# A change to a kernel

A Trainium2 kernel in raw Bass. Each change is traced through the code before it is run; then its result is given, and at the end why.

## The inputs

From the reference program:

~~~python
D_MODEL = 1024
BATCH = 1
SEQ = 256
DEPTH = 2
GRID_W = 64
CTX_LEN = 256
HEAD_DIM = 64
N_SLOTS = D_MODEL // HEAD_DIM
CONV_CH = D_MODEL // 2
CONV_W = 3
NA_HEADS = N_SLOTS // 2
NA_ROWS = 8
NA_COLS = 16
SWA_HEADS = N_SLOTS // 2
SWA_KV_HEADS = max(1, SWA_HEADS // 4)
SWA_WINDOW = 128
BLOCK = 128
DIFF_HEADS = N_SLOTS // 4
D_FF = 256 * math.ceil(8 * D_MODEL / 3 / 256)
N_EXPERTS = 8
TOP_K = 2
D_FF_EXPERT = D_FF // 2
ROPE_THETA = 10000.0
EPS = 1e-6
NEG = -1e30
N_EVEN = (DEPTH + 1) // 2
N_ODD = DEPTH // 2
NA_W = NA_HEADS * HEAD_DIM
EV_Q = 3 * CONV_CH + NA_W
EV_KV = 2 * NA_W
EV_OUT = CONV_CH + NA_W
C_Q = SWA_HEADS * HEAD_DIM
C_KV = SWA_KV_HEADS * HEAD_DIM
D_QK = DIFF_HEADS * 2 * HEAD_DIM
D_V = DIFF_HEADS * 2 * HEAD_DIM
OD_Q = C_Q + D_QK
OD_KV = 2 * C_KV + D_QK + D_V
OD_OUT = C_Q + D_V
NORM_EPS = 1e-6
D_FF_2 = 2816
CONV_CH_2 = 1024
CONV_WIDTH = 31
SSM_D_INNER = 1024
SSM_HEAD_DIM = 64
SSM_HEADS = SSM_D_INNER // SSM_HEAD_DIM
SSM_GROUPS = 2
def setup_inputs(seed=0):
    out = dict(first_inputs(seed))
    for name, value in second_inputs(seed + 1).items():
        if name != "x":
            out[name + "_2"] = value
    return out
def setup_inputs(seed=0):
    import zlib
    import numpy as np
    out = dict(_drawn_inputs(seed))
    spreads = {}
    factors = {'ev_q_g': 8.0,
     'ev_k_g': 8.0,
     'ev_rpb': 8.0,
     'od_cq_g': 8.0,
     'od_ck_g': 8.0,
     'od_sink': 8.0,
     'od_dq_g': 6.592,
     'od_dk_g': 3.808,
     'od_lam_q1': 2.892,
     'od_lam_k2': 4.086,
     'od_subln_g': 3.364,
     'conv_dw_b_2': 2.708,
     'conv_ln_b_2': 5.211,
     'ssm_conv_b_2': 3.173}
    for name, (base, spread) in spreads.items():
        noise = np.random.default_rng([zlib.crc32(name.encode()), seed]).standard_normal(out[name].shape)
        drawn = base * np.exp(spread * noise) if base else spread * noise
        out[name] = jnp.asarray(drawn.astype(out[name].dtype))
    for name, factor in factors.items():
        out[name] = (out[name] * factor).astype(out[name].dtype)
    return out
~~~

## The kernel

This version passes the check below. Parts that the changes do not touch are left out, as marked.

~~~python
from contextlib import ExitStack
import concourse.bass as bass
from concourse import mybir
import numpy as np
F32 = mybir.dt.float32
F32R = mybir.dt.float32r
ACT = mybir.ActivationFunctionType
ALU = mybir.AluOpType
AX = mybir.AxisListType
P = 128
TOK = 256
NT = TOK // P
D = 1024
KD = D // P
N = 512
HD = 64
RAWS = 4
EPS = 1e-6
LAM_INIT = 0.8 - 0.6 * float(np.exp(-0.3))
FF = 2816
FE = 1408
EXPERTS = 8
HYB = 4624
TAPS = 31
SSM_H = 16
STOP = 99
# ... lines 27 to 29 left out
        self.turn = None
        self.per = 0
    def at(self, ahead=0):
        if self.turn is None:
            return self.n + ahead
        return self.turn * self.per + (self.n + ahead)
# ... lines 36 to 39 left out
class Turns:
    def __init__(self, turn, times, counts):
        self.times = times
        self.start = [(c, c.n, per) for c, per in counts]
        for c, per in counts:
            c.turn, c.per = turn, per
    def end(self):
        for c, n, per in self.start:
            assert c.n == n + per, (c.n, n, per)
            c.turn, c.n = None, n + per * self.times
class Chain:
    def __init__(self, eng, sem, plan, key):
        self.eng, self.sem, self.plan, self.key, self.n = eng, sem, plan, key, 0
    def put(self, ins, name=None):
        ins.then_inc(self.sem, 1)
        self.n += 1
        for each in name if isinstance(name, tuple) else (name,):
            if each:
                self.plan["new"][each] = (self.key, self.n)
        return ins
    def link(self, ins, name=None):
        self.put(ins, name)
        self.eng.wait_ge(self.sem, self.n)
def constants():
    i = np.arange(P)
    ident = np.eye(P)
    upto = (i[:, None] <= i[None, :]) * 1.0
    after = (i[:, None] > i[None, :]) * 1.0
    pick = np.zeros((P, 2))
    pick[[0, 2, 4], 0] = 1
    pick[[1, 3, 4], 1] = 1
    lat = np.repeat(pick[:, 0:1], P, 1)
# ... lines 72 to 78 stand in the diff
    c0 = np.clip(col - 8, 0, 64 - 16)
    near = np.where((kcol >= c0[..., None]) & (kcol < c0[..., None] + 16), 0.0, -1e30)
# ... lines 81 to 96 left out
def program(nc, a, out, plan):
    plan["new"] = {}
    old = plan["old"]
    ctx = ExitStack()
    sems = {}
    def sem(name):
        if name not in sems:
            sems[name] = ctx.enter_context(nc.semaphore(name))
        return sems[name]
    def sb(name, shape, dt=F32):
        return ctx.enter_context(nc.sbuf_tensor(name, shape, dt))
# ... lines 108 to 110 left out
    raw = [sb(f"raw{i}", [P, 4, N]) for i in range(RAWS)]
    whi = [sb(f"whi{i}", [P, 2, N], F32R) for i in range(4)]
    wlo = [sb(f"wlo{i}", [P, 2, N], F32R) for i in range(4)]
    xhi = sb("xhi", [P, KD, TOK], F32R)
    xlo = sb("xlo", [P, KD, TOK], F32R)
# ... lines 116 to 126 stand in the diff
    ss = sb("ss", [P, 96])
    negm = sb("negm", [P, 64])
    den = sb("den", [P, 64])
    mhalf = sb("mhalf", [P, 96])
    seed = sb("seed", [P, 2])
    logits = sb("logits", [P, NT, EXPERTS])
    rank = sb("rank", [P, NT, EXPERTS])
    gate = sb("gate", [P, NT, EXPERTS])
    dtraw = sb("dtraw", [P, NT, SSM_H])
    ones = sb("ones", [P, P])
# ... lines 137 to 139 left out
    cmp = sb("cmp", [P, EXPERTS * EXPERTS])
    cmp2 = sb("cmp2", [P, EXPERTS * EXPERTS])
# ... lines 142 to 144 left out
    def region(prefix, **parts):
        inner = ExitStack()
        got = {}
        for name, (shape, dt) in parts.items():
            got[name] = inner.enter_context(nc.sbuf_tensor(f"{prefix}_{name}", shape, dt))
        inner.close()
        layouts.append(got)
        return got
# ... lines 153 to 165 left out
    R_G = region("g", p=([P, NT, HYB], F32), pad=([P, 12, TOK + 3], F32), xc=([P, 12, TOK], F32),
# ... lines 167 to 172 stand in the diff
                 one=([P, P], F32R))
    psum = [ctx.enter_context(nc.psum_tensor(f"bank{i}", [P, N], F32)) for i in range(8)]
    G, U, O, T = psum[0:2], psum[2:4], psum[4:6], psum[6:8]
# ... lines 176 to 198 left out
    class Load:
        def __init__(self, eng):
            self.eng, self.r = eng, Count()
        def unit(self, src, kt, n):
            slot = self.r.n % RAWS
            if self.r.n >= RAWS:
                self.eng.wait_ge(sem("w_lo"), twice(self.r, 2 - 2 * RAWS))
            to = raw[slot][:, 0:3:2, 0:n] if kt == 2 else raw[slot][:, 0:kt, 0:n]
            self.eng.dma_start(to, src).then_inc(sem(f"raw_in{slot}"), 16)
            self.r.n += 1
# ... lines 209 to 211 left out
    class Split:
        def __init__(self, eng, high):
            self.eng, self.high = eng, high
            self.r = Count()
# ... lines 216 to 227 stand in the diff
                    if self.r.turn is not None:
                        v = self.r.turn * (16 * self.r.per // RAWS) + v
# ... lines 230 to 254 stand in the diff
                self.r.n += 1
    class Use:
# ... lines 257 to 259 left out
        def unit(self, xh, xl, k0, kt, n, banks, start, stop):
# ... lines 261 to 263 left out
                self.eng.wait_ge(sem("w_lo"), twice(self.r, j + 1))
# ... lines 265 to 282 left out
    FFN_SEMS = ("silu_done", "product_ready", "turned", "turned_hi", "turned_lo", "y_done")
# ... lines 284 to 293 stand in the diff
    def load_ffn(ld, w1, w3, w2, f):
        ws = widths(f)
        def pair(c0, n):
            for w in (w1, w3):
                ld.columns(w, D, c0, n)
# ... lines 299 to 319 left out
        def counts(self, per, pairs, ys):
            c = [(self.s.r, per), (self.pairs, pairs), (self.ys, ys)]
            if isinstance(self.s, Split):
                c.append((self.s.used, per))
            return c
    class FfnPe(Ffn):
        def turn_over(self, n):
            self.eng.wait_ge(sem("product_ready"), self.pairs.at(0))
            self.eng.wait_ge(sem("turned_lo"), self.pairs.at(-1))
            for f in range(n // P):
                for t in range(NT):
                    c = (f % 2) * TOK + t * P
                    ins = nc.tensor.transpose(T[f // 2][:, c:c + P], hs[:, t, f * P:f * P + P], ident)
            ins.then_inc(sem("turned"), 1)
        def pair(self, n, former):
            self.eng.wait_ge(sem("silu_done"), self.pairs.at(0))
            self.s.unit(xhi, xlo, 0, 4, n, G, True, False)
            if former:
                self.turn_over(former)
            self.s.unit(xhi, xlo, 4, 4, n, G, False, True)
            self.eng.wait_ge(sem("product_ready"), self.pairs.at(0))
            self.eng.wait_ge(sem("y_done"), self.ys.at(0))
            self.s.unit(xhi, xlo, 0, 4, n, U, True, False)
            self.s.unit(xhi, xlo, 4, 4, n, U, False, True)
            self.pairs.n += 1
# ... lines 345 to 348 left out
                self.eng.wait_ge(sem("y_done"), self.ys.at(0))
                if c == 1:
                    self.eng.wait_ge(sem("product_ready"), self.pairs.at(0))
                for n, (k0, kt) in enumerate(spans(f // P)):
                    if c == 0:
                        self.eng.wait_ge(sem("turned_lo"), self.pairs.at(0 if k0 + kt > last_tile else -1))
# ... lines 355 to 358 left out
    class FfnAct(Ffn):
        def turned_hi(self, n, tile):
            def work():
                self.eng.wait_ge(sem("turned"), self.pairs.at(0))
                if not isinstance(tile, int):
                    self.eng.wait_ge(sem("turned"), 1)
                for b in range(0, n, TOK):
                    k = min(2, (n - b) // P)
                    at = slice(tile + b // P, tile + b // P + k) if isinstance(tile, int) \
                        else bass.ds(tile + b // P, k)
                    ins = nc.scalar.activation(hhi[:, at, :].rearrange("p k t -> p (k t)"),
                                               T[b // TOK][:, 0:k * TOK], ACT.Copy)
                ins.then_inc(sem("turned_hi"), 1)
            return work
        def pair(self, n, former, tile):
            def silu():
                self.eng.wait_ge(sem("product_ready"), self.pairs.at(0))
                for t in range(NT):
                    ins = nc.scalar.activation(sg[:, t, 0:n], G[t][:, 0:n], ACT.Silu)
                ins.then_inc(sem("silu_done"), 1)
            self.s.step(self.turned_hi(former, tile) if former else None)
            self.s.step(silu)
            self.s.step()
            self.s.step()
            self.pairs.n += 1
        def down(self, f, post=None):
            ws = widths(f)
            last = len(spans(f // P)) - 1
            for c, banks in enumerate((O, U)):
                for n, _ in enumerate(spans(f // P)):
                    self.s.step(self.turned_hi(ws[-1], (len(ws) - 1) * 4) if c == n == 0
                                else (lambda: post(c, banks)) if post and n == last else None)
            self.ys.n += 2
    class FfnDve(Ffn):
        def turned_lo(self, n, tile):
            def work():
                self.eng.wait_ge(sem("turned_hi"), self.pairs.at(0))
                for b in range(0, n, TOK):
                    k = min(2, (n - b) // P)
                    at = slice(tile + b // P, tile + b // P + k) if isinstance(tile, int) \
                        else bass.ds(tile + b // P, k)
                    flat = "p k t -> p (k t)"
                    ins = nc.vector.tensor_tensor(hlo[:, at, :].rearrange(flat), T[b // TOK][:, 0:k * TOK],
# ... lines 402 to 424 stand in the diff
                def half_of_y():
                    if post:
# ... lines 427 to 437 stand in the diff
                                else half_of_y if n == last else None)
            self.ys.n += 2
    def dense(side, post=None):
# ... lines 441 to 443 left out
        with side.eng.Fori(1, full) as i:
            turns = Turns(i - 1, full - 1, side.counts(PER_PAIR, 1, 0))
            side.pair(*((N, N) if pe else (N, N, (i - 1) * 4)))
            turns.end()
# ... lines 448 to 467 stand in the diff
            self.chain = Chain(eng, sem(f"{key}_done"), plan, key)
            self.put, self.link = self.chain.put, self.chain.link
            self.outs = Count()
        def after(self, *names):
            for name in names:
                if plan["dry"]:
                    continue
                key, n = old[name]
                self.eng.wait_ge(sem(f"{key}_done"), n)
    def project_load(ld, w, k, cols_, first=0, extra=None):
# ... lines 478 to 481 left out
    def project_pe(e, s, xs, cols_, tag, extra=None):
        for c in range(0, cols_, N):
            n = min(N, cols_ - c)
            if e.outs.n >= 3:
                e.eng.wait_ge(sem("out_done"), e.outs.n - 2)
# ... lines 487 to 495 left out
    def project_act(e, s, k, cols_, to, extra=None, post=None):
# ... lines 497 to 538 left out
    xf = y[:, :, :].rearrange("p t d -> p (t d)").rearrange("p (k c) -> p k c", k=KD)
# ... lines 540 to 542 left out
        pairs = [G, U, O]
# ... lines 544 to 546 left out
        banks = norm_banks(e, tag[:3] == "in_")
# ... lines 548 to 557 left out
    def norm_dve(e, src, tag, to=None):
# ... lines 559 to 572 left out
        banks = norm_banks(e, tag[:3] == "in_")
# ... lines 574 to 582 left out
                    e.put(ins, f"{tag}:xT{b}")
# ... lines 584 to 596 stand in the diff
        else:
            e.link(nc.vector.tensor_copy(seed[:, 1:2], seed[:, 0:1]))
# ... lines 599 to 605 stand in the diff
    srow, ssig, mr = (R_S[n] for n in ("srow", "ssig", "mr"))
# ... lines 607 to 610 left out
    def setup_pool(e):
# ... lines 612 to 614 left out
        for tile, row, src in prm_src:
            side_load(e, params[row:row + src.shape[0], tile, :], src, "params")
# ... lines 617 to 622 stand in the diff
        e.put(nc.tensor.transpose(psum[4][:, 0:16], srow[0:16, :], ident[0:16, 0:16]), "scol")
# ... lines 624 to 667 left out
        for g, part in enumerate((2, 5)):
# ... lines 669 to 672 left out
        bank = (G, U, O)[e.outs.n % 3][0]
        for k0 in (0, 4):
# ... lines 675 to 683 left out
        e.eng.wait_ge(sem("y_done"), ffn.ys.n)
        for _ in EARLY:
# ... lines 686 to 698 left out
        bank = (G, U, O)[e.outs.n % 3][0]
        part, c0 = c // 2, c * N % D
        to = {0: mr[0:4, c0:c0 + N], 1: mr[0:4, D + c0:D + c0 + N], 2: gates[0:4, 0, c0:c0 + N],
              3: late_rows[0:4, c0:c0 + N], 4: late_rows[0:4, D + c0:D + c0 + N],
              5: gates[0:4, 1, c0:c0 + N]}[part]
# ... lines 704 to 725 left out
        for _ in EARLY:
# ... lines 727 to 739 left out
    SC, PT = psum[0:2], psum[2:4]
# ... lines 741 to 743 left out
        last = len(items)
# ... lines 745 to 812 left out
    def over(col_ap, heads, width):
        return col_ap.rearrange("p (h o) -> p h o", o=1).broadcast_to([P, heads, width])
# ... lines 815 to 874 left out
        both = p_e[:, st, t, 1536:2560].rearrange("p (a h d) -> p a h d", a=2, d=HD)
# ... lines 876 to 974 left out
    def heads_out_act(e, tag, first=4, scale=1.0):
# ... lines 976 to 1044 left out
        part, c = src[:, t, hd * HD:(hd + n) * HD], root_at(src, t, hd)
        e.link(nc.vector.tensor_tensor(by_head(part), by_head(part), over(ss[:, c:c + n], n, HD), ALU.mult))
    def odd_gain_dve(e, src, hd, n, t, name=None):
        part, g0 = src[:, t, hd * HD:(hd + n) * HD], gain_at(src, hd)
# ... lines 1049 to 1051 left out
        part = src[:, t, hd * HD:(hd + n) * HD]
# ... lines 1053 to 1055 left out
        part = src[:, t, hd * HD:(hd + n) * HD]
# ... lines 1057 to 1123 left out
    def window_sinks_dve(e, base):
        e.eng.wait_ge(sem("exp_done"), base + 16)
        e.eng.wait_ge(sem("max_done"), base + 16)
# ... lines 1127 to 1134 left out
    def diff_out_dve(e, base):
        e.eng.wait_ge(sem("out_ready"), base + 16)
        e.eng.wait_ge(sem("exp_done"), base + 16)
# ... lines 1138 to 1153 left out
        e.after("subln:root")
# ... lines 1155 to 1182 stand in the diff
        e.link(nc.vector.tensor_tensor(vtop[:, 6:8], vtop[:, 4:6], vtop[:, 2:4], ALU.mult))
        for t in range(NT):
            e.link(nc.vector.tensor_scalar(gate[:, t, :], rank[:, t, :], 0.0, vtop[:, 4 + t:5 + t], ALU.is_equal,
                                           ALU.mult))
# ... lines 1187 to 1195 stand in the diff
                e.after(f"{tag}:y{c}")
            at = 84 + 2 * t + c
# ... lines 1198 to 1234 left out
    def conf_pool(e, dep):
# ... lines 1236 to 1242 stand in the diff
        if k % 2:
# ... lines 1244 to 1295 left out
        for half in range(2):
# ... lines 1297 to 1328 left out
        for pair in (DVE_TILES,):
# ... lines 1330 to 1345 left out
        for half in range(2):
# ... lines 1347 to 1387 left out
        e.link(nc.scalar.activation(ABS, ABS, ACT.Exp, scale=-1.0))
        e.link(nc.scalar.activation(ABS, ABS, ACT.Ln, bias=onec[:, 0:1]))
# ... lines 1390 to 1488 left out
        step = lambda ap: ap.rearrange("p (o h) -> p o h", o=1).broadcast_to([P, NT, SSM_H])
# ... lines 1490 to 1493 left out
        e.link(nc.vector.scalar_tensor_tensor(out=DT.rearrange("p t h -> p (t h)"), in0=DT.rearrange("p t h -> p (t h)"),
                                              scalar=0.0, in1=ABS.rearrange("p t h -> p (t h)"),
                                              op0=ALU.max, op1=ALU.add))
# ... lines 1497 to 1660 left out
    with ctx:
        block = ctx.enter_context(nc.Block())
        @block.sync
        def _(sp):
# ... lines 1665 to 1673 left out
            if on(3):
                mod_load(ld, 1, EARLY)
                for st, (n, first) in enumerate(((OW, 0), (OW - OQ, OQ))):
# ... lines 1677 to 1688 stand in the diff
                project_load(ld, a["hyb_w_out_2"][0], 2 * D, D)
# ... lines 1690 to 1699 left out
            if not plan["dry"]:
                key, n = old["final"]
                sp.wait_ge(sem("dve_done"), n)
            sp.dma_start(out[0].rearrange("(t p) d -> p t d", p=P), h[:, :, :]).then_inc(sem("stored"), 16)
            sp.wait_ge(sem("stored"), 16)
# ... lines 1705 to 1744 left out
        def _(act):
# ... lines 1746 to 1776 left out
            if on(3):
# ... lines 1778 to 1790 left out
                heads_out_act(e, "att_w", 0)
# ... lines 1792 to 1802 stand in the diff
                norm_act(e, h, "in_h", lambda k: gain_b2(0, 2)[:, k:k + 1], None, "ra0:h")
# ... lines 1804 to 1824 left out
        def _(dve):
# ... lines 1826 to 1858 left out
            if on(3):
# ... lines 1860 to 1868 left out
                e.eng.wait_ge(sem("out_done"), e.outs.n)
# ... lines 1870 to 1875 left out
                        cut_x(e, "cat_o", ((i - 4) // 2,), lambda b: f"att_w:oT{b}")
# ... lines 1877 to 1889 stand in the diff
                e.eng.wait_ge(sem("y_done"), f.ys.n)
# ... lines 1891 to 1894 left out
                e.eng.wait_ge(sem("out_done"), e.outs.n)
# ... lines 1896 to 1900 left out
            if on(6):
                for i, tag in enumerate(("a1", "b0")):
                    norm_dve(e, h, tag)
                    dense(f, lambda c, banks: post_gain_dve(e, "r" + tag, 2 + i, c, banks))
                    e.eng.wait_ge(sem("y_done"), f.ys.n)
# ... lines 1906 to 1919 left out
                e.eng.wait_ge(sem("y_done"), f.ys.n)
# ... lines 1921 to 1923 left out
        def _(pe):
# ... lines 1925 to 1927 left out
            pe.sem_inc(sem("turned"), 1)
# ... lines 1929 to 1954 left out
            if on(3):
# ... lines 1956 to 1966 left out
                project_pe(e, s, [(xhi, xlo, KD)], D, "out_o")
# ... lines 1968 to 1977 stand in the diff
                dense(f)
# ... lines 1979 to 1982 left out
                e.eng.wait_ge(sem("out_done"), e.outs.n)
# ... lines 1984 to 2010 left out
    rows, width = TOK // 64, 64
# ... lines 2012 to 2024 left out
    plan = {"old": {}, "dry": True, "stop": STOP}
    build(plan)
    plan = {"old": plan["new"], "dry": False, "stop": STOP}
# ... lines 2028 to 2030 left out
~~~

## The check

Each version is built for the chip and then run in the instruction-level simulator with its race detector on. The run must end, and the outputs must be finite and agree with the reference within bounds. A version can fail by a data race, a semaphore race, a deadlock, NaN or inf, wrong values, a read of memory that it has not written, or a refusal by the build. The simulator fills memory that was never written with NaN and refuses most reads of bytes that still belong to an earlier tile.

## Change 1, to the kernel above

~~~diff
--- before.py
+++ after.py
@@ -72,7 +72,8 @@
     ctx = np.repeat(pick[:, 1:2], P, 1)
     e = np.arange(EXPERTS)
     before = np.broadcast_to((e[None, :] < e[:, None]).reshape(1, -1) * 1.0, (P, EXPERTS * EXPERTS))
-    base = np.concatenate([ident, upto, after, lat, ctx, before, pick], 1)
+    iota = np.broadcast_to(np.arange(TOK + 1) * 1.0, (P, TOK + 1))
+    base = np.concatenate([ident, upto, after, lat, ctx, before, pick, iota], 1)
     tok = np.arange(TOK).reshape(NT, P).T
     key = np.arange(TOK)
     col, kcol = tok % 64, key % 64
@@ -116,11 +117,12 @@
     tmp = sb("tmp", [P, NT, D])
     gates = sb("gates", [P, 2, D])
     spad = sb("spad", [P, KD, P], F32R)
-    kb = sb("kb", [P, 5 * P + 64 + 2])
+    kb = sb("kb", [P, 5 * P + 64 + 2 + TOK + 1])
     ident, upto, after = kb[:, 0:P], kb[:, P:2 * P], kb[:, 2 * P:3 * P]
     pick_lat, pick_ctx = kb[:, 3 * P:4 * P], kb[:, 4 * P:5 * P]
     before = kb[:, 5 * P:5 * P + 64]
     pick = kb[:, 5 * P + 64:5 * P + 66]
+    from0, from1 = kb[:, 5 * P + 66:5 * P + 66 + TOK], kb[:, 5 * P + 67:5 * P + 67 + TOK]
     cols = sb("cols", [P, 5, P])
     mod = sb("mod", [P, 4, KD, 2])
     scal = sb("scal", [P, 2, KD, 2])
@@ -167,6 +169,13 @@
                  a1=([P, 2, 4, P], F32), dt=([P, 6, NT, SSM_H], F32), row=([P, 3, SSM_H], F32),
                  dec=([P, 2, SSM_H], F32))
     R_G2 = region("g2", p=([P, NT, HYB], F32), x2hi=([P, KD, TOK], F32R), x2lo=([P, KD, TOK], F32R))
+    FT = FE // P
+    R_M = region("m", hhi=([P, FT, TOK], F32R), hlo=([P, FT, TOK], F32R), xmhi=([P, NT, D], F32R),
+                 xmlo=([P, NT, D], F32R), ohi=([P, NT, D], F32R), olo=([P, NT, D], F32R),
+                 sel=([P, NT, TOK], F32R), selT=([P, 2, NT, TOK], F32R), mask=([P, NT, EXPERTS], F32),
+                 kept=([P, NT, EXPERTS], F32), turn=([P, EXPERTS], F32), order=([P, EXPERTS * EXPERTS], F32),
+                 slot=([P, NT, EXPERTS], F32), weight=([P, NT, EXPERTS], F32), share=([P, NT], F32),
+                 ids=([P, EXPERTS], mybir.dt.int32))
     QKV = 4608
     R_A = region("a", p=([P, NT, QKV], F32), qT=([P, 12, TOK], F32), kT=([P, 12, TOK], F32),
                  dist=([P, NT, TOK], F32R), dil=([P, 3, NT, TOK], F32R), slope=([P, 8, P], F32R),
@@ -216,12 +225,17 @@
             self.used = Count()
             self.total = old.get("units", (0, 10 ** 6))[1]
             self.beside, self.steps = None, 0
+            self.shapes, self.until = {}, None
         def with_(self, beside):
             self.beside, self.steps = beside, 0
         def half(self, j):
             if self.r.turn is None and self.r.n >= self.total:
                 return
             slot, s = self.r.n % RAWS, (2 * self.r.n + j) % 4
+            rows, n = 2, N
+            if self.r.turn is None and self.r.n in self.shapes:
+                rows, n = self.shapes[self.r.n][j], self.shapes[self.r.n][2]
+            part, whole = raw[slot][:, 2 * j:2 * j + rows, 0:n], whi[s][:, 0:rows, 0:n]
             if self.high:
                 if j == 0:
                     v = 16 * (self.r.n // RAWS + 1)
@@ -230,25 +244,27 @@
                     self.eng.wait_ge(sem(f"raw_in{slot}"), v)
                 if 2 * self.r.n + j >= 4:
                     self.eng.wait_ge(sem("w_used"), twice(self.r, j - 3))
-                nc.scalar.activation(whi[s][:, :, :], raw[slot][:, 2 * j:2 * j + 2, :], ACT.Copy)\
-                    .then_inc(sem("w_hi"), 1)
+                nc.scalar.activation(whole, part, ACT.Copy).then_inc(sem("w_hi"), 1)
             else:
                 self.eng.wait_ge(sem("w_hi"), twice(self.r, j + 1))
-                nc.vector.tensor_tensor(wlo[s][:, :, :], raw[slot][:, 2 * j:2 * j + 2, :],
-                                        whi[s][:, :, :].bitcast(F32), ALU.subtract)\
+                nc.vector.tensor_tensor(wlo[s][:, 0:rows, 0:n], part, whole.bitcast(F32), ALU.subtract)\
                     .then_inc(sem("w_lo"), 1)
         def step(self, between=None):
-            self.half(0)
+            ahead = self.until is None or self.r.n < self.until
+            if ahead:
+                self.half(0)
             self.used.n += 1
             if between:
                 self.eng.wait_ge(sem("w_used"), twice(self.used, 0))
                 between()
-            self.half(1)
-            self.r.n += 1
+            if ahead:
+                self.half(1)
+                self.r.n += 1
             if self.beside:
                 self.beside(self.steps)
                 self.steps += 1
         def first(self):
+            self.until = None
             for _ in range(2):
                 self.half(0)
                 self.half(1)
@@ -284,10 +300,9 @@
     def widths(f):
         return [N] * (f // N) + ([f % N] if f % N else [])
     def spans(k):
-        step = 3 if k == FE // P else 4
-        return [(k0, min(step, k - k0)) for k0 in range(0, k, step)]
-    PER_PAIR, PER_EXPERT = 4, 4 * len(widths(FE)) + 2 * len(spans(FE // P))
-    assert PER_EXPERT % RAWS == 0 and PER_PAIR % RAWS == 0
+        return [(k0, min(4, k - k0)) for k0 in range(0, k, 4)]
+    PER_PAIR = 4
+    assert PER_PAIR % RAWS == 0
     hs = tmp[:, :, N:2 * N]
     sg = tmp[:, :, 0:N]
     hhi, hlo = R_F["hhi"], R_F["hlo"]
@@ -402,23 +417,18 @@
                                                   hhi[:, at, :].bitcast(F32).rearrange(flat), ALU.subtract)
                 ins.then_inc(sem("turned_lo"), 1)
             return work
-        def pair(self, n, former, tile, gate_of=None):
+        def pair(self, n, former, tile):
             def product():
                 self.eng.wait_ge(sem("silu_done"), self.pairs.at(1))
                 for t in range(NT):
-                    if gate_of is None:
-                        ins = nc.vector.tensor_tensor(hs[:, t, 0:n], sg[:, t, 0:n], U[t][:, 0:n], ALU.mult)
-                    else:
-                        ins = nc.vector.scalar_tensor_tensor(
-                            out=hs[:, t, 0:n], in0=sg[:, t, 0:n], scalar=gate[:, t, bass.ds(gate_of, 1)],
-                            in1=U[t][:, 0:n], op0=ALU.mult, op1=ALU.mult)
+                    ins = nc.vector.tensor_tensor(hs[:, t, 0:n], sg[:, t, 0:n], U[t][:, 0:n], ALU.mult)
                 ins.then_inc(sem("product_ready"), 1)
             self.s.step(self.turned_lo(former, tile) if former else None)
             self.s.step()
             self.s.step()
             self.s.step(product)
             self.pairs.n += 1
-        def down(self, f, add, post=None):
+        def down(self, f, post=None):
             ws = widths(f)
             last = len(spans(f // P)) - 1
             for c, banks in enumerate((O, U)):
@@ -427,11 +437,7 @@
                         post(c, banks).then_inc(sem("y_done"), 1)
                         return
                     for t in range(NT):
-                        part = y[:, t, c * N:c * N + N]
-                        if add:
-                            ins = nc.vector.tensor_tensor(part, part, banks[t][:, :], ALU.add)
-                        else:
-                            ins = nc.vector.tensor_copy(part, banks[t][:, :])
+                        ins = nc.vector.tensor_copy(y[:, t, c * N:c * N + N], banks[t][:, :])
                     ins.then_inc(sem("y_done"), 1)
                 for n, _ in enumerate(spans(f // P)):
                     self.s.step(self.turned_lo(ws[-1], (len(ws) - 1) * 4) if c == n == 0
@@ -448,20 +454,8 @@
         side.pair(*((FF % N, N) if pe else (FF % N, N, (full - 1) * 4)))
         if pe:
             side.down(FF)
-        elif isinstance(side, FfnDve):
-            side.down(FF, False, post)
         else:
             side.down(FF, post)
-    def experts(side):
-        pe, dve = isinstance(side, FfnPe), isinstance(side, FfnDve)
-        with side.eng.Fori(0, EXPERTS) as e:
-            turns = Turns(e, EXPERTS, side.counts(PER_EXPERT, len(widths(FE)), 2))
-            former = None
-            for j, n in enumerate(widths(FE)):
-                side.pair(*((n, former) if pe else (n, former, 4 * (j - 1)) + ((e,) if dve else ())))
-                former = n
-            side.down(*((FE, True) if dve else (FE,)))
-            turns.end()
     class Engine:
         def __init__(self, eng, key):
             self.eng, self.key = eng, key
@@ -584,13 +578,14 @@
     def follow(e, s, tag, pairs=4):
         for b in range(pairs):
             s.needs[2 * b] = lambda b=b: e.after(f"{tag}:x{b}")
-    def resid_pe(e, tag, pick_, g, *deps):
+    GATES = (psum[6], psum[7])
+    def resid_pe(e, tag, pick_, g, *deps, banks=GATES):
         e.after(*deps)
         for c in range(2):
-            ins = nc.tensor.matmul(psum[6 + c][:, :], pick_[0:5, :], gates[0:5, g, c * N:c * N + N],
+            ins = nc.tensor.matmul(banks[c][:, :], pick_[0:5, :], gates[0:5, g, c * N:c * N + N],
                                    start=True, stop=True)
         e.put(ins, tag + ":gate")
-    def resid_dve(e, hh, tag, outs=None):
+    def resid_dve(e, hh, tag, outs=None, banks=GATES):
         e.after(tag + ":gate")
         if outs is not None:
             e.eng.wait_ge(sem("out_done"), outs)
@@ -599,7 +594,7 @@
         for t in range(NT):
             for c in range(2):
                 part = y[:, t, c * N:c * N + N]
-                e.put(nc.vector.tensor_tensor(part, part, psum[6 + c][:, :], ALU.mult))
+                e.put(nc.vector.tensor_tensor(part, part, banks[c][:, :], ALU.mult))
             e.eng.wait_ge(e.chain.sem, e.chain.n)
             e.link(nc.vector.tensor_tensor(hh[:, t, :], hh[:, t, :], y[:, t, :], ALU.add),
                    (f"{tag}:h{t}", tag + ":h"))
@@ -617,6 +612,7 @@
         for n, t in (("x", h), ("ctx", hc)):
             side_load(e, t[:, :, :], a[n][0].rearrange("(t p) d -> p t d", p=P), n)
         e.link(nc.gpsimd.memset(mhalf[:, :], -0.5), "mhalf")
+        e.link(nc.gpsimd.memset(ones[:, :], 1.0), "ones")
     def setup_pe(e):
         loaded(e, "base")
         loaded(e, "c", 2)
@@ -1155,28 +1151,77 @@
         for t in range(NT):
             e.link(nc.vector.tensor_tensor(heads(tmp[:, t, 0:N]), heads(tmp[:, t, 0:N]),
                                            over(ss[:, t * 4:t * 4 + 4], 4, P), ALU.mult), "att_d:o")
+    mhi, mlo, xmhi, xmlo, ohi, olo, sel, selT, mask, kept, turn, order, slot_of, weight, share, ids = R_M.values()
+    flatM = lambda ap: ap.rearrange("p k t -> p (k t)")
+    pairs8 = lambda ap: ap.rearrange("p (e j) -> p e j", j=EXPERTS)
+    def wide(i):
+        return 2 if i < 3 else 1
+    EXPERT_SPANS = spans(FT)
+    UNITS = [(2, 2, n) for n in widths(FE) for _ in range(PER_PAIR)] + \
+        [(min(2, kt), max(0, kt - 2), N) for _ in range(2) for _, kt in EXPERT_SPANS]
+    EXPERT_SHAPES = UNITS * EXPERTS
+    def expert_shapes(s, ahead):
+        for i, shape in enumerate(EXPERT_SHAPES):
+            s.shapes[s.used.n + ahead + i] = shape
+        s.until = s.used.n + ahead
+    def moe_norm_dve(e):
+        for t in range(NT):
+            e.after(f"moe:root{t}")
+            e.put(nc.vector.tensor_scalar(tmp[:, t, :], h[:, t, :], ss[:, t:t + 1], None, ALU.mult), f"moe:xn{t}")
     def router_pe(e):
+        e.after("moe:xf7")
         for t in range(NT):
             for k in range(KD):
                 ins = nc.tensor.matmul(psum[4 + t][:, 0:EXPERTS], xf[:, k, t * P:t * P + P],
                                        router[:, k * EXPERTS:(k + 1) * EXPERTS], start=k == 0, stop=k == KD - 1)
         e.put(ins, "logits")
+        for t in range(NT):
+            for k in range(KD):
+                ins = nc.tensor.transpose((G, T)[t][k // 4][:, k % 4 * P:k % 4 * P + P], xf[:, k, t * P:t * P + P],
+                                          ident)
+        e.put(ins, "rows_ps")
+        e.after("masks_moe", "ones")
+        at = lambda i: psum[4][:, 64 + 8 * i:72 + 8 * i]
+        nc.tensor.matmul(at(0), upto, mask[:, 0, :], start=True, stop=True)
+        nc.tensor.matmul(at(1), upto, mask[:, 1, :], start=True, stop=False)
+        nc.tensor.matmul(at(1), ones[:, :], mask[:, 0, :], start=False, stop=True)
+        nc.tensor.matmul(at(2), ones[:, :], mask[:, 0, :], start=True, stop=False)
+        e.put(nc.tensor.matmul(at(2), ones[:, :], mask[:, 1, :], start=False, stop=True), "counts")
+    def ranks_dve(e, of, to):
+        lj = of.rearrange("p (o j) -> p o j", o=1).broadcast_to([P, EXPERTS, EXPERTS])
+        le = over(of, EXPERTS, EXPERTS)
+        e.link(nc.vector.tensor_tensor(pairs8(cmp[:, :]), lj, le, ALU.is_gt))
+        e.link(nc.vector.tensor_tensor(pairs8(cmp2[:, :]), lj, le, ALU.is_equal))
+        e.link(nc.vector.tensor_tensor(cmp2[:, :], cmp2[:, :], before, ALU.mult))
+        e.link(nc.vector.tensor_tensor(cmp[:, :], cmp[:, :], cmp2[:, :], ALU.add))
+        e.link(nc.vector.tensor_reduce(to, pairs8(cmp[:, :]), AX.X, ALU.add))
+    def picked_dve(e, of, to):
+        e.link(nc.vector.tensor_tensor(pairs8(cmp[:, :]), pairs8(order[:, :]),
+                                       of.rearrange("p (o j) -> p o j", o=1).broadcast_to([P, EXPERTS, EXPERTS]),
+                                       ALU.mult))
+        e.link(nc.vector.tensor_reduce(to, pairs8(cmp[:, :]), AX.X, ALU.add))
     def router_dve(e):
         e.after("logits")
         for t in range(NT):
             e.link(nc.vector.tensor_copy(logits[:, t, :], psum[4 + t][:, 0:EXPERTS]))
-        e.link(nc.vector.memset(y[:, :, :], 0.0))
-        pairs = lambda ap: ap.rearrange("p (e j) -> p e j", j=EXPERTS)
+        for t in range(NT):
+            ranks_dve(e, logits[:, t, :], rank[:, t, :])
+            e.link(nc.vector.tensor_scalar(mask[:, t, :], rank[:, t, :], 1.5, None, ALU.is_lt), "masks_moe")
         for t in range(NT):
             e.link(nc.vector.max(top[:, t, :], logits[:, t, :]))
             e.link(nc.vector.tensor_tensor(vtop[:, t:t + 1], top[:, t, 1:2], top[:, t, 0:1], ALU.subtract), "gap")
-            lj = logits[:, t:t + 1, :].broadcast_to([P, EXPERTS, EXPERTS])
-            le = over(logits[:, t, :], EXPERTS, EXPERTS)
-            e.link(nc.vector.tensor_tensor(pairs(cmp[:, :]), lj, le, ALU.is_gt))
-            e.link(nc.vector.tensor_tensor(pairs(cmp2[:, :]), lj, le, ALU.is_equal))
-            e.link(nc.vector.tensor_tensor(cmp2[:, :], cmp2[:, :], before, ALU.mult))
-            e.link(nc.vector.tensor_tensor(cmp[:, :], cmp[:, :], cmp2[:, :], ALU.add))
-            e.link(nc.vector.tensor_reduce(rank[:, t, :], pairs(cmp[:, :]), AX.X, ALU.add))
+        e.after("counts")
+        e.link(nc.vector.tensor_copy(kept[:, 0, :], psum[4][:, 80:88]))
+        ranks_dve(e, kept[:, 0, :], turn[:, :])
+        e.link(nc.vector.tensor_tensor(pairs8(order[:, :]), over(from0[:, 0:EXPERTS], EXPERTS, EXPERTS),
+                                       turn[:, :].rearrange("p (o j) -> p o j", o=1)
+                                       .broadcast_to([P, EXPERTS, EXPERTS]), ALU.is_equal))
+        picked_dve(e, from0[:, 0:EXPERTS], kept[:, 1, :])
+        e.link(nc.vector.tensor_copy(ids[:, :], kept[:, 1, :]), "expert ids")
+        for t in range(NT):
+            e.link(nc.vector.tensor_tensor(mask[:, t, :], mask[:, t, :], psum[4][:, 64 + 8 * t:72 + 8 * t], ALU.mult))
+            picked_dve(e, mask[:, t, :], slot_of[:, t, :])
+        select_dve(e, 0)
         e.after("gap exp")
         e.link(nc.vector.tensor_scalar(vtop[:, 4:6], vtop[:, 2:4], 1.0, None, ALU.add))
         e.link(nc.vector.reciprocal(vtop[:, 4:6], vtop[:, 4:6]))
@@ -1187,9 +1232,250 @@
             e.link(nc.vector.tensor_scalar(cmp[:, 0:EXPERTS], rank[:, t, :], 1.0, vtop[:, 6 + t:7 + t],
                                            ALU.is_equal, ALU.mult))
             e.link(nc.vector.tensor_tensor(gate[:, t, :], gate[:, t, :], cmp[:, 0:EXPERTS], ALU.add))
+            picked_dve(e, gate[:, t, :], weight[:, t, :])
+        e.put(nc.vector.tensor_copy(seed[:, 1:2], seed[:, 0:1]), "weights0")
+        for t in range(NT):
+            e.after(f"rows_hi{t}")
+            for b in range(2):
+                rows = slice(b * N, b * N + N)
+                e.put(nc.vector.tensor_tensor(xmlo[:, t, rows], (G, T)[t][b][:, :], xmhi[:, t, rows].bitcast(F32),
+                                              ALU.subtract), "rows_lo")
     def router_act(e):
+        e.after("rows_ps")
+        for t in range(NT):
+            for b in range(2):
+                e.put(nc.scalar.activation(xmhi[:, t, b * N:b * N + N], (G, T)[t][b][:, :], ACT.Copy), f"rows_hi{t}")
         e.after("gap")
         e.link(nc.scalar.activation(vtop[:, 2:4], vtop[:, 0:2], ACT.Exp), "gap exp")
+    def select_dve(e, i):
+        n = wide(i) * P
+        for t in range(NT):
+            e.put(nc.vector.tensor_scalar(sel[:, t, 0:n], from1[:, 0:n], slot_of[:, t, i:i + 1], None, ALU.is_equal),
+                  f"sel{i}")
+    def select_pe(e, i):
+        e.after(f"sel{i}", "weights0")
+        for j in range(wide(i)):
+            for t in range(NT):
+                mine = sel[:, t, j * P:j * P + P].bitcast(F32)
+                nc.tensor.transpose(G[j][:, t * P:t * P + P], mine, ident)
+            for t in range(NT):
+                ins = nc.tensor.matmul(G[j][:, TOK:TOK + 1], sel[:, t, j * P:j * P + P].bitcast(F32),
+                                       weight[:, t, i:i + 1], start=t == 0, stop=t == NT - 1)
+        e.put(ins, f"sel_ps{i}")
+    def gather_pe(e, i, r):
+        n = wide(i) * P
+        for banks, rows in ((G, xmhi), (T, xmlo)):
+            for k in range(4):
+                at = k * n
+                for t in range(NT):
+                    ins = nc.tensor.matmul(banks[at // N][:, at % N:at % N + n],
+                                           rows[:, t, (4 * r + k) * P:(4 * r + k) * P + P], sel[:, t, 0:n],
+                                           start=t == 0, stop=t == NT - 1)
+        e.put(ins, f"moe_ps{i}{r}")
+    def gather_act(e, i, r):
+        w = wide(i)
+        e.after(f"moe_ps{i}{r}")
+        for banks, x_ in ((G, xhi), (T, xlo)):
+            for j in range(w):
+                k0, ks = 4 * r + 2 * j, 4 // w
+                e.put(nc.scalar.activation(x_[:, k0:k0 + ks, 0:w * P],
+                                           banks[j][:, :].rearrange("p (k t) -> p k t", k=ks), ACT.Copy), f"moe_x{i}{r}")
+    def select_act(e, i):
+        e.after(f"sel_ps{i}")
+        for j in range(wide(i)):
+            e.put(nc.scalar.activation(share[:, j:j + 1], G[j][:, TOK:TOK + 1], ACT.Copy))
+            e.put(nc.scalar.activation(selT[:, i % 2, j, :], G[j][:, 0:TOK], ACT.Copy), f"selT{i}")
+    def sum_banks(i):
+        return [O, T] if wide(i) == 2 else [(G[1], O[1]), (U[1], T[1])]
+    def scatter_pe(e, i):
+        w = wide(i)
+        e.after(f"selT{i}")
+        for c in range(2):
+            for t in range(NT):
+                bank = sum_banks(i)[c][t]
+                for j in range(w):
+                    for part in (ohi, olo):
+                        first = j == 0 and part is ohi and (w == 2 or i == 3)
+                        last = j == w - 1 and part is olo and (w == 2 or i == EXPERTS - 1)
+                        ins = nc.tensor.matmul(bank[:, :], selT[:, i % 2, j, t * P:t * P + P],
+                                               part[:, j, c * N:c * N + N], start=first, stop=last)
+        e.put(ins, f"scattered{i}")
+    def added_dve(e, i):
+        e.after(f"scattered{i}")
+        for c in range(2):
+            for t in range(NT):
+                part = y[:, t, c * N:c * N + N]
+                bank = sum_banks(i)[c][t]
+                if i == 0:
+                    e.put(nc.vector.tensor_copy(part, bank[:, :]), f"added{i}")
+                else:
+                    e.put(nc.vector.tensor_tensor(part, part, bank[:, :], ALU.add), f"added{i}")
+    def experts_pe(e, f):
+        s = f.s
+        def turn_over(i, n):
+            w = wide(i)
+            e.eng.wait_ge(sem("product_ready"), f.pairs.at(0))
+            e.eng.wait_ge(sem("turned_lo"), f.pairs.at(-1))
+            for q in range(n // P):
+                for t in range(w):
+                    c = q * w * P + t * P
+                    ins = nc.tensor.transpose(T[c // N][:, c % N:c % N + P], hs[:, t, q * P:q * P + P], ident)
+            ins.then_inc(sem("turned"), 1)
+        e.after("rows_lo")
+        select_pe(e, 0)
+        e.after("selT0")
+        gather_pe(e, 0, 0)
+        e.after("moe_x00")
+        gather_pe(e, 0, 1)
+        for i in range(EXPERTS):
+            w = wide(i)
+            former = None
+            for j, n in enumerate(widths(FE)):
+                e.eng.wait_ge(sem("silu_done"), f.pairs.at(0))
+                if j == 0:
+                    e.after(f"moe_x{i}1")
+                s.unit(xhi, xlo, 0, 4, n, G[:w], True, False)
+                if j == 0:
+                    if i:
+                        e.eng.wait_ge(sem("y_done"), f.ys.at(0))
+                        scatter_pe(e, i - 1)
+                else:
+                    if j == 1 and 1 <= i <= 3:
+                        e.after(f"added{i - 1}")
+                    turn_over(i, former)
+                s.unit(xhi, xlo, 4, 4, n, G[:w], False, True)
+                e.eng.wait_ge(sem("product_ready"), f.pairs.at(0))
+                e.eng.wait_ge(sem("y_done"), f.ys.at(0))
+                s.unit(xhi, xlo, 0, 4, n, U[:w], True, False)
+                s.unit(xhi, xlo, 4, 4, n, U[:w], False, True)
+                f.pairs.n += 1
+                former = n
+            last_tile = (len(widths(FE)) - 1) * 4
+            for c, banks in enumerate((O, U)):
+                e.eng.wait_ge(sem("y_done"), f.ys.at(0))
+                if c == 1:
+                    e.eng.wait_ge(sem("product_ready"), f.pairs.at(0))
+                for u, (k0, kt) in enumerate(EXPERT_SPANS):
+                    if c == 0:
+                        e.eng.wait_ge(sem("turned_lo"), f.pairs.at(0 if k0 + kt > last_tile else -1))
+                    s.unit(mhi, mlo, k0, kt, N, banks[:w], u == 0, k0 + kt == FT)
+                    if c == 0 and u == 0:
+                        turn_over(i, former)
+                        if i + 1 < EXPERTS:
+                            e.eng.wait_ge(sem("silu_done"), f.pairs.at(0))
+                            select_pe(e, i + 1)
+                    if i + 1 < EXPERTS and c == 0 and u == 2:
+                        e.after(f"selT{i + 1}")
+                        gather_pe(e, i + 1, 0)
+                    if i + 1 < EXPERTS and c == 1 and u == 1:
+                        e.after(f"moe_x{i + 1}0")
+                        gather_pe(e, i + 1, 1)
+            f.ys.n += 2
+        e.eng.wait_ge(sem("y_done"), f.ys.at(0))
+        scatter_pe(e, EXPERTS - 1)
+    def turned_views(i, n, tile):
+        w = wide(i)
+        for b in range(0, n * w, N):
+            k = min(N, n * w - b) // (w * P)
+            at = tile + b // (w * P)
+            yield mhi[:, at:at + k, 0:w * P], mlo[:, at:at + k, 0:w * P], \
+                T[b // N][:, 0:k * w * P].rearrange("p (k t) -> p k t", k=k)
+    def experts_act(e, f):
+        s = f.s
+        def turned_hi(i, n, tile):
+            def work():
+                e.eng.wait_ge(sem("turned"), f.pairs.at(0))
+                for hi_, _, bank in turned_views(i, n, tile):
+                    ins = nc.scalar.activation(hi_, bank, ACT.Copy)
+                ins.then_inc(sem("turned_hi"), 1)
+            return work
+        select_act(e, 0)
+        gather_act(e, 0, 0)
+        gather_act(e, 0, 1)
+        s.first()
+        for i in range(EXPERTS):
+            w = wide(i)
+            former = None
+            for j, n in enumerate(widths(FE)):
+                def silu():
+                    e.eng.wait_ge(sem("product_ready"), f.pairs.at(0))
+                    for t in range(w):
+                        ins = nc.scalar.activation(sg[:, t, 0:n], G[t][:, 0:n], ACT.Silu)
+                    ins.then_inc(sem("silu_done"), 1)
+                s.step(turned_hi(i, former, (j - 1) * 4) if former else None)
+                s.step(silu)
+                s.step()
+                s.step()
+                f.pairs.n += 1
+                former = n
+            def out_hi(c, banks):
+                for t in range(w):
+                    e.put(nc.scalar.activation(ohi[:, t, c * N:c * N + N], banks[t][:, :], ACT.Copy), f"ohi{i}{c}")
+            def turned_and_selected():
+                turned_hi(i, former, (len(widths(FE)) - 1) * 4)()
+                if i + 1 < EXPERTS:
+                    select_act(e, i + 1)
+            s.step(turned_and_selected)
+            s.step()
+            s.step(lambda: out_hi(0, O))
+            if i + 1 < EXPERTS:
+                gather_act(e, i + 1, 0)
+            s.step()
+            s.step()
+            if i + 1 < EXPERTS:
+                gather_act(e, i + 1, 1)
+            s.step(lambda: out_hi(1, U))
+            f.ys.n += 2
+    def experts_dve(e, f):
+        s = f.s
+        def turned_lo(i, n, tile):
+            def work():
+                e.eng.wait_ge(sem("turned_hi"), f.pairs.at(0))
+                for hi_, lo_, bank in turned_views(i, n, tile):
+                    ins = nc.vector.tensor_tensor(lo_, bank, hi_.bitcast(F32), ALU.subtract)
+                ins.then_inc(sem("turned_lo"), 1)
+            return work
+        s.first()
+        for i in range(EXPERTS):
+            w = wide(i)
+            former = None
+            for j, n in enumerate(widths(FE)):
+                def product():
+                    e.eng.wait_ge(sem("silu_done"), f.pairs.at(1))
+                    if j == 0:
+                        e.after(f"selT{i}")
+                    for t in range(w):
+                        ins = nc.vector.scalar_tensor_tensor(out=hs[:, t, 0:n], in0=sg[:, t, 0:n],
+                                                             scalar=share[:, t:t + 1], in1=U[t][:, 0:n],
+                                                             op0=ALU.mult, op1=ALU.mult)
+                    ins.then_inc(sem("product_ready"), 1)
+                    if j == 0 and i + 1 < EXPERTS:
+                        select_dve(e, i + 1)
+                s.step(turned_lo(i, former, (j - 1) * 4) if former else None)
+                s.step((lambda: added_dve(e, i - 1)) if j == 0 and 1 <= i <= 3 else None)
+                s.step()
+                s.step(product)
+                f.pairs.n += 1
+                former = n
+            def out_lo(c, banks):
+                e.after(f"ohi{i}{c}")
+                for t in range(w):
+                    ins = nc.vector.tensor_tensor(olo[:, t, c * N:c * N + N], banks[t][:, :],
+                                                  ohi[:, t, c * N:c * N + N].bitcast(F32), ALU.subtract)
+                ins.then_inc(sem("y_done"), 1)
+            s.step(turned_lo(i, former, (len(widths(FE)) - 1) * 4))
+            s.step()
+            s.step(lambda: out_lo(0, O))
+            s.step()
+            s.step()
+            s.step(lambda: out_lo(1, U))
+            f.ys.n += 2
+        e.after(f"scattered{EXPERTS - 1}")
+        for c in range(2):
+            for t in range(NT):
+                part = y[:, t, c * N:c * N + N]
+                e.put(nc.vector.tensor_tensor(part, part, sum_banks(EXPERTS - 1)[c][t][:, :], ALU.add))
+        e.eng.wait_ge(e.chain.sem, e.chain.n)
     def post_sums_act(e, tag, c, banks):
         for t in range(NT):
             if t == 1:
@@ -1236,7 +1522,6 @@
         e.after(dep)
         side_load(e, xhead[:, :, :], a["hyb_w_in_2"][0, :, HYB - SSM_H:HYB].rearrange("(k p) e -> p k e", p=P), "xhead")
         e.link(nc.gpsimd.memset(hpad[:, :, 0:TAPS - 1], 0.0), "hpad zero")
-        e.link(nc.gpsimd.memset(ones[:, :], 1.0), "ones")
     DVE_TILES, PE_TILES = range(0, KD // 2), range(KD // 2, KD)
     diagonals = [t_[:, :, :].rearrange("p t d -> p (t d)").rearrange("p (j c) -> p j c", c=P) for t_ in (y, tmp)]
     def diagonal_tap(k, j):
@@ -1677,12 +1962,14 @@
                     project_load(ld, a["od_w_in"][0], D, n, first, late(1, st, lambda c: mod_load(ld, 1, (c,))))
                 project_load(ld, a["od_w_out"][0], D, D)
             if on(4):
-                with sp.Fori(0, EXPERTS) as x:
-                    turns = Turns(x, EXPERTS, [(ld.r, PER_EXPERT)])
+                if not plan["dry"]:
+                    key, n = old["expert ids"]
+                    sp.wait_ge(sem("dve_done"), n)
+                for i in range(EXPERTS):
+                    x = sp.value_load(ids[0:1, i:i + 1], min_val=0, max_val=EXPERTS - 1)
                     load_ffn(ld, a["moe_w1"][0, bass.ds(x, 1)].rearrange("o k n -> (o k) n"),
                              a["moe_w3"][0, bass.ds(x, 1)].rearrange("o k n -> (o k) n"),
                              a["moe_w2"][0, bass.ds(x, 1)].rearrange("o k n -> (o k) n"), FE)
-                    turns.end()
             if on(5):
                 load_ffn(ld, *ffn2_weights(0, 0), FF)
                 project_load(ld, a["hyb_w_in_2"][0], D, HYB - SSM_H)
@@ -1792,11 +2079,12 @@
                 attn_act(e, ATT0[3], D_ITEMS)
                 e.after("sublng")
                 heads_out_act(e, "att_d", 4, sublng[:, 0:1])
+                expert_shapes(s, 4)
                 project_act(e, s, D, D, lambda t, c, n: y[:, t, c:c + n])
             if on(4):
                 norm_act(e, h, "moe", lambda k: scal[:, 1, k, 0:1], lambda k: mod[:, 2, k, 0:1], "res_o:h")
                 router_act(e)
-                experts(f)
+                experts_act(e, f)
             if on(5):
                 norm_act(e, h, "a0", lambda k: gain_b2(0, 0)[:, k:k + 1], None, "res_m:h")
                 dense(f, lambda c, banks: post_sums_act(e, "ra0", c, banks))
@@ -1877,13 +2165,14 @@
                 attn_dve(e, ATT0[3], D_ITEMS, None, every=window_half)
                 diff_out_dve(e, ATT0[3])
                 cut_x(e, "cat_o", range(2, 4), lambda b: f"att_d:oT{b}")
+                expert_shapes(s, 4)
                 project_dve(e, s, D, D)
                 resid_dve(e, h, "res_o", e.outs.n)
             if on(4):
-                norm_dve(e, h, "moe")
+                moe_norm_dve(e)
                 router_dve(e)
-                experts(f)
-                resid_dve(e, h, "res_m")
+                experts_dve(e, f)
+                resid_dve(e, h, "res_m", banks=(psum[0], psum[6]))
             if on(5):
                 norm_dve(e, h, "a0")
                 dense(f, lambda c, banks: post_gain_dve(e, "ra0", 0, c, banks))
@@ -1968,10 +2257,9 @@
                 resid_pe(e, "res_o", pick_lat, 0)
             if on(4):
                 norm_pe(e, "moe")
-                e.after("moe:x")
                 router_pe(e)
-                experts(f)
-                resid_pe(e, "res_m", pick_lat, 1)
+                experts_pe(e, f)
+                resid_pe(e, "res_m", pick_lat, 1, banks=(psum[0], psum[6]))
             if on(5):
                 norm_pe(e, "a0", "res_m:h")
                 follow(e, s, "a0")
~~~

### Trace

1. Hunks, in the diff's order.
   - `iota` (257 columns) joins `base`. `kb` grows to `5P+66+257`, and `from0`/`from1` are views of it.
   - Region `R_M` is added.
   - `Split` gets `shapes` and `until`.
   - `spans` loses its step of 3. `PER_EXPERT` and the expert loop go, and so do `gate_of` and `add`.
   - `resid_*` takes `banks`.
   - The `ones` memset moves to `setup_pool`.
   - The router gains masks, counts, order, `ids`, slots, weights and token rows.
   - New functions select, gather, run and scatter the experts over all eight banks.
   - SP reads `ids` by `value_load`.
   - Call sites change to match.

2. Constants. `5P+64+2+257` equals the width of `base`. `from0` starts at the value 0 and `from1` one column later at 1, ending at 256. Both lie inside `kb`.

3. `R_M` bytes per partition: 22528 (hidden) + 32768 (four row tensors) + 2048 (`sel`) + 4096 (`selT`) + 584 (small parts) = 62024. `R_G`'s three printed parts alone take 36992+12432+12288 = 61712, and more of its parts follow, so the largest region probably does not grow. `R_M.values()` gives 16 entries for 16 names, in the declared order.

4. Can one 128-token tile drop tokens for ranks 3 to 7? There are 256·2 = 512 assignments. The fourth largest count is at most 512/4 = 128. `wide(i)` is 2 only for the first three, which covers 256. No token is lost.

5. Router arithmetic. `mask` is rank < 1.5, so two experts per token. `at(0)` and `at(1)` give inclusive prefix positions, the latter with tile 0's total added. `at(2)` is the total. `order[e,j]` is `turn[j]==e`, so `picked_dve` permutes ids, slots and gates alike. The mask times its position is 0 for unpicked tokens and never equals `from1` ≥ 1. The starts in `psum[4]` clear bank bits, but each group has ended before the next starts. The logits in columns 0:8 were copied before `masks_moe`.

6. Router waits. PE puts `rows_ps` before waiting for `masks_moe`. ACT waits `rows_ps` and then `gap`; DVE waits `logits`, then `counts`, then `gap exp`, then `rows_hi`. No cycle forms. ACT reads each of G and T before DVE does, through `rows_hi{t}`. `moe:xf7` and `moe:root{t}` are put on omitted lines, so their existence is not decided here.

7. Units. `widths(1408)` is 512, 512, 384, giving 12 units. `spans(11)` is (0,4),(4,4),(8,3), giving 6 for two halves. That makes 18 per expert. Is 18 not divisible by `RAWS` a fault? The expert loop is now Python, and slots and `raw_in` counts come from the running `r.n`. A later Fori still has a multiple of four per turn. The total of 144 keeps the counts consistent.
   For kt=3 the shape is (2,1,N): raw rows 0:2 and 2:3, matching the load of `0:kt`.

8. `until`. The output projection has 4 units. `r` starts 2 ahead, splits in steps 0 and 1, and stops at `used+4`. `first()` clears `until` and splits two expert units. The stop lets ACT and DVE reach the router before any expert weight exists. SP waits for `expert ids`, which DVE links before select, so no deadlock.

9. Expert 0 entry. PE waits `rows_lo`, then `sel0` and `weights0`. It transposes into G[j][:,0:256] and puts shares in column 256. ACT reads them and puts `selT0`; gather then uses G and T. The second gather waits `moe_x00`, and the first unit waits `moe_x01`. In the wide case k·256 spans both banks of a pair; ACT's ks=2, k0=4r+2j agrees. In the narrow case 4·128 fills `banks[0]` only, ks=4.

10. Middle trip, i=1, pair 0. After unit 0, PE waits `y_done` for both output halves of expert 0, so `ohi` and `olo` are complete. It scatters into O and T. T's gather contents were read, by `moe_x11`. DVE's step 1 adds them. Can `turn_over` overwrite T early? `if j == 1 and 1 <= i <= 3: e.after(f"added{i - 1}")` stops it. The same wait covers O before the down products.

11. Trips 3 to 7. Scatter 2 goes to O and T during i=3. Scatter 3 starts G[1], O[1], U[1], T[1] during i=4, when everything else uses G[0], U[0], O[0], T[0]: narrow `turn_over` has c ≤ 384, and select and gather use index 0. Nobody clears the bits of those four banks until i=7, so accumulation with `start=False` holds. `res_m` uses banks 0 and 6, not 1, 3, 5 or 7. Closed.

12. Down phase. After unit 0, PE turns the last pair, waits `silu_done`, and selects i+1 into G. ACT's step 0 waits `turned` and then `sel_ps`. Does ACT stall a unit PE needs first? PE needs none between. Units 1 and 2: unit 1 was split earlier, and unit 2's second half follows on ACT once select completes. Gather 0 follows unit 2, which waited `turned_lo`, so T is free. ACT's `gather_act` comes after step 2. PE then has units 3 and 4, already split by steps 1 and 2. Gather 1 needs `moe_x{i+1}0`, which ACT issues before step 3. Unit 5 is split in step 3. No cycle.

13. Reused SBUF. `sel` for i+1 is written after product 0 of i, whose silu needs units issued after the last gather of i. `share` is overwritten only after `turned`, hence after the last product. `selT` alternates; slot (i+1)%2 was read by scatter i−1, before `sel_ps{i+1}` on PE's in-order matmuls. `xhi` is overwritten only after `w_used` passed a down unit. `y` aliases `xf`; its first write waits `scattered0`, after PE's row transposes. The Trainium skill's PSUM page raises a collision error for two engines on one bank; `ohi{i}{c}` and `turned_hi` order ACT before DVE on shared banks.

14. `turned_views`. Wide 384 gives k=2 at tile 8 and k=1 at tile 10, the last of 11. Narrow 384 gives k=3 at tile 8. Destinations fit.

15. Final sums. DVE waits `scattered7`, adds four banks and waits its chain. `resid_pe` on bank 0 follows the silus, on bank 6 it follows `turned_lo`; both precede scatter 7 in PE waits.

16. Left open: whether `Use.unit` loops over the banks passed (it now gets one), what `dep` releases Pool's writes into a region that may alias `R_M`, and SP's registers for eight `value_load`s. Those lines are omitted.

17. Weighing. No printed line gives a race, cycle or wrong index. The riskiest new access is the scatter into O/T between two units of a pair, closed by the `y_done` wait, `moe_x{i}1` and the `added{i - 1}` wait. The remaining risk lies in omitted helpers. The forecast is a pass.

Verdict before the run: it passes the check (chance of passing: 75 in 100).

### Result

The version passed the check. It also gave the right result on a Trainium2 chip.

## Why change 1 passed

A near version failed with a data race:

~~~text
PsumBankConflict: PSUM bank conflict (core 0): Activation READ(bank0) and the earlier PE WRITE(bank0) both use PSUM bank 0, partitions 0-31, and nothing orders them: the earlier instruction is PE instruction #4839 and engine Activation is only synchronized with PE instructions through #4820.
Prior Instruction I-15689 :  PE Matmult wait:S[w_lo]>=381 out=[dt.float32@bank0_set:[[512, 128], [1, 512]]] in=[dt.float32r@whi0_set:[[1024, 128], [1, 512]], dt.float32r@xhi_set:[[2048, 128], [1, 128]]] start_tensor_calc=True stop_tensor_calc=False tile_size=(128, 128) tile_position=(0, 0) 
[cut]
~~~

From that version to this one:

~~~diff
--- before.py
+++ after.py
@@ -1334,8 +1334,7 @@
                 e.eng.wait_ge(sem("silu_done"), f.pairs.at(0))
                 if j == 0:
-                    e.after(f"moe_x{i}0")
+                    e.after(f"moe_x{i}1")
                 s.unit(xhi, xlo, 0, 4, n, G[:w], True, False)
                 if j == 0:
-                    e.after(f"moe_x{i}1")
                     if i:
                         e.eng.wait_ge(sem("y_done"), f.ys.at(0))
~~~

The place that the near version broke is the start of an expert. `gather_pe(e, i, 1)` fills the G and T banks. `gather_act` must copy both out before PE reuses them. The expert's first unit, `s.unit(xhi, xlo, 0, 4, n, G[:w], True, False)`, writes G again.

This unit reads only the first four k-tiles of x, so as far as data goes `moe_x{i}0` would be enough. The bank does need more: ACT's second-half copies, put under `moe_x{i}1`, still read G. The passing code has `e.after(f"moe_x{i}1")` ahead of that unit.

The near version waited there for `moe_x{i}0` and put the `moe_x{i}1` wait after the unit. Its message fits: a PE Matmult into bank0, start flag set, stop flag clear, moving operand `whi0`, stationary operand `xhi`, and an Activation read of bank0 ordered only behind PE #4820, not #4839. The printed part of the message does not show the Activation instruction, but the read fits a `gather_act` copy of `G[0]`: the lines that differ only move the unit's wait from the first-half copies to the second-half ones. `silu_done` does not cover that copy.

The rule comes from the message: two engines on one PSUM bank and partitions must be ordered. The Trainium skill's PSUM page agrees and describes a hardware error with wrong reads. For the near version on a chip: not run. The passing version's correct chip result is reported separately.

The trace in hindsight. The forecast was right. Step 9 met the deciding line, "the first unit waits `moe_x01`", but gave no reason. Step 10 used `moe_x11` only to free T for the scatter. Neither says that the first unit overwrites G while ACT may still be copying the second gather. Step 17 then ranked the scatter into O and T as riskiest, though it did list `moe_x{i}1`. So the line was found and the danger it guards was only partly named.

The recounted figures hold: 62024 bytes, 18 units per expert, 144 in all. The result settles step 16's doubts, the banks loop in `Use.unit`, Pool's release and SP's registers, and step 6's `moe:xf7` and `moe:root{t}`, all of which rest on left-out lines.

To carry over. When matmuls are placed between gathers that share PSUM banks, check that the wait before the next write of a bank covers the last read of that bank by another engine, as well as the data the matmul itself reads.
